# A change to a kernel

A Trainium2 kernel in Tile. Each change is traced through the code before it is run; then its result is given, and at the end why.

## The inputs

From the reference program:

~~~python
D_MODEL = 2048
BATCH = 1
SEQ = 256
DEPTH = 1
DEC_BATCH = 8
DEC_SEQ = 1
PAST_LEN = 2048
PAGE_SIZE = 128
HGRN_WIDTH = D_MODEL // 2
HGRN_HEAD_DIM = 128
HGRN_HEADS = HGRN_WIDTH // HGRN_HEAD_DIM
HGRN_CHUNK = 16
S5_WIDTH = D_MODEL - HGRN_WIDTH
S5_GROUP = 16
S5_GROUPS = S5_WIDTH // S5_GROUP
S5_STATE = 64
FFN_HIDDEN = -(-8 * D_MODEL // (3 * 256)) * 256
IN_PROJ_WIDTH = 4 * HGRN_WIDTH + S5_WIDTH + 2 * D_MODEL
RMS_EPS = 1e-6
kernel_name = 'hgrn2_s5_gated_hybrid_step'
_drawn_inputs = setup_inputs
def setup_inputs(seed: int = 0) -> dict:
    key = jax.random.key(seed)
    ks = jax.random.split(key, 26)
    nrm = jax.random.normal
    L, D, hw, sw = DEPTH, D_MODEL, HGRN_WIDTH, S5_WIDTH
    G, N, P = S5_GROUPS, S5_STATE, S5_GROUP
    inp = {}
    inp['x_prompt'] = nrm(ks[0], (BATCH, SEQ, D), jnp.float32)
    inp['x_sample'] = nrm(ks[1], (DEC_BATCH, DEC_SEQ, D), jnp.float32)
    inp['state_hgrn'] = 0.3 * nrm(ks[2], (L, DEC_BATCH, HGRN_HEADS, HGRN_HEAD_DIM, HGRN_HEAD_DIM), jnp.float32)
    inp['state_s5_re'] = 0.1 * nrm(ks[3], (L, DEC_BATCH, G, N), jnp.float32)
    inp['state_s5_im'] = 0.1 * nrm(ks[4], (L, DEC_BATCH, G, N), jnp.float32)
    inp['lb_logits'] = 0.1 * nrm(ks[5], (L + 1, hw), jnp.float32)
    inp['norm1_g'] = 1.0 + 0.02 * nrm(ks[6], (L, D), jnp.float32)
    inp['w_in'] = nrm(ks[7], (L, D, IN_PROJ_WIDTH), jnp.float32) * D ** -0.5
    inp['hgrn_norm_g'] = 1.0 + 0.02 * nrm(ks[8], (L, hw), jnp.float32)
    inp['s5_lam_re'] = -0.5 + 0.01 * nrm(ks[9], (L, G, N), jnp.float32)
    inp['s5_lam_im'] = (math.pi * jnp.arange(N, dtype=jnp.float32))[None, None, :] + 0.01 * nrm(ks[10], (L, G, N), jnp.float32)
    inp['s5_log_dt'] = jax.random.uniform(ks[11], (L, G), jnp.float32, math.log(1e-3), math.log(1e-1))
    inp['s5_B_re'] = nrm(ks[12], (L, G, N, P), jnp.float32) * (2 * P) ** -0.5
    inp['s5_B_im'] = nrm(ks[13], (L, G, N, P), jnp.float32) * (2 * P) ** -0.5
    inp['s5_C_re'] = nrm(ks[14], (L, G, P, N), jnp.float32) * N ** -0.5
    inp['s5_C_im'] = nrm(ks[15], (L, G, P, N), jnp.float32) * N ** -0.5
    inp['s5_D'] = nrm(ks[16], (L, sw), jnp.float32)
    inp['w_s5_glu'] = nrm(ks[17], (L, sw, 2 * sw), jnp.float32) * sw ** -0.5
    inp['w_proj_a'] = nrm(ks[18], (L, hw, D), jnp.float32) * hw ** -0.5
    inp['w_proj_b'] = nrm(ks[19], (L, sw, D), jnp.float32) * sw ** -0.5
    inp['w_out'] = nrm(ks[20], (L, D, D), jnp.float32) * D ** -0.5
    inp['norm2_g'] = 1.0 + 0.02 * nrm(ks[21], (L, D), jnp.float32)
    inp['w_ffn_up'] = nrm(ks[22], (L, D, 2 * FFN_HIDDEN), jnp.float32) * D ** -0.5
    inp['w_ffn_down'] = nrm(ks[23], (L, FFN_HIDDEN, D), jnp.float32) * FFN_HIDDEN ** -0.5
    inp['final_norm_g'] = 1.0 + 0.02 * nrm(ks[24], (D,), jnp.float32)
    return inp
def setup_inputs(seed=0):
    import zlib
    import numpy as np
    out = dict(_drawn_inputs(seed))
    spreads = {}
    factors = {'hgrn_norm_g': 8.0,
     's5_lam_re': 4.736,
     's5_C_re': 2.929,
     's5_C_im': 2.877,
     'norm2_g': 3.941,
     'final_norm_g': 2.819}
    for name, (base, spread) in spreads.items():
        noise = np.random.default_rng([zlib.crc32(name.encode()), seed]).standard_normal(out[name].shape)
        drawn = base * np.exp(spread * noise) if base else spread * noise
        out[name] = jnp.asarray(drawn.astype(out[name].dtype))
    for name, factor in factors.items():
        out[name] = (out[name] * factor).astype(out[name].dtype)
    return out
~~~

## The kernel

This version passes the check below. Parts that the changes do not touch are left out, as marked.

~~~python
import math
from contextlib import ExitStack
import concourse.bass as bass
import concourse.tile as tile
from concourse import mybir
from concourse._compat import with_exitstack
from concourse.masks import make_identity
F32 = mybir.dt.float32
F32R = mybir.dt.float32r
I32 = mybir.dt.int32
AF = mybir.ActivationFunctionType
ALU = mybir.AluOpType
MUL, ADD, SUB = ALU.mult, ALU.add, ALU.subtract
PSUM = bass.MemoryType.PSUM
DRAM = bass.MemoryType.DRAM
P = 128
D = 2048
NP = 256
NS = 8
NT = NP + NS
KD = D // P
HW = 1024
FF = 5632
NFF = FF // P
EPS = 1e-6
UK = 4
UN = 256
NRAW = 4
NSPL = 3
LATE = 130.0
# ... lines 31 to 37 stand in the diff
    t = ap.rearrange("p (n a) -> p a n", a=2) if len(ap.shape) == 2 else ap.rearrange("p j (n a) -> p j a n", a=2)
    return t
def lying(ap):
    return ap.rearrange("p (a n) -> p a n", a=2) if len(ap.shape) == 2 else ap.rearrange("p j (a n) -> p j a n", a=2)
def moving(ap):
    return ap.rearrange("p (a n) -> p n a", a=2)
def bc(ap, axis, n):
    shape = list(ap.shape)
    shape.insert(axis, n)
    return ap.unsqueeze(axis).broadcast_to(shape)
@with_exitstack
def hybrid_step(ctx: ExitStack, tc: tile.TileContext, x_prompt, x_sample, state_hgrn, state_s5_re,
                state_s5_im, lb_logits, norm1_g, w_in, hgrn_norm_g, s5_lam_re, s5_lam_im, s5_log_dt,
# ... lines 51 to 54 left out
    PE, V, S, G = nc.tensor, nc.vector, nc.scalar, nc.gpsimd
    ctx.enter_context(tc.manual_schedule())
    clk = {"pe": 0.0, "v": 0.0, "a": 0.0, "g": 0.0, "q": 0.0}
    st = {"dma": 0, "split": 0, "mm": 0, "slot": 0, "cur": None, "hurry": False, "table": None}
    wrote, read, rings, who = {}, {}, {}, {}
    def name_of(ap):
        t = ap.tensor
        n = t.name
        if n not in who:
            who[n] = None
            tag, meta = getattr(t, "tag", None), getattr(t, "tag_meta", None)
            bufs = getattr(meta, "bufs", None)
# ... lines 67 to 73 left out
    def run(e, ns, out, ins, late=0.0):
        t = clk[e]
        names = [name_of(a) for a in ins if isinstance(a, bass.AP)]
        o = name_of(out)
        for n in names:
            if not (e == "pe" and who[n] == "pe"):
                t = max(t, wrote.get(n, 0.0) + LATE)
        if who[o] != e:
            t = max(t, wrote.get(o, 0.0) + LATE)
        t = max(t, read.get(o, 0.0))
        t += ns
        clk[e] = t
        for n in names:
            read[n] = max(read.get(n, 0.0), t + late)
        wrote[o] = max(wrote.get(o, 0.0), t + late)
        who[o] = e
        if st["cur"]:
            st["cur"].done = max(st["cur"].done, t + late)
        return t
# ... lines 93 to 97 left out
    def tt(out, a, b, op):
        V.tensor_tensor(out, a, b, op=op)
        return run("v", 70 + 1.04 * size(out), out, (a, b))
    def stt(out, a, s, b, op0, op1):
        V.scalar_tensor_tensor(out, a, s, b, op0=op0, op1=op1)
        return run("v", 70 + 1.04 * size(out), out, (a, s, b))
    def ts(out, a, s1, s2=None, op0=MUL, op1=None):
        if op1 is None:
            V.tensor_scalar(out, a, s1, s2, op0=op0)
        else:
            V.tensor_scalar(out, a, s1, s2, op0=op0, op1=op1)
        return run("v", 70 + 0.6 * size(out), out, (a, s1, s2))
    def vcopy(out, a):
        V.tensor_copy(out, a)
        return run("v", 70 + 0.8 * size(out), out, (a,))
    def scan(out, a, b):
        V.tensor_tensor_scan(out, a, b, 0.0, op0=MUL, op1=ADD)
        return run("v", 70 + 1.04 * size(out), out, (a, b))
    def where(out, m, a):
        V.copy_predicated(out, m, a)
        return run("v", 70 + 1.04 * size(out), out, (out, m, a))
    def act(out, a, f=AF.Copy, **kw):
        S.activation(out, a, f, **kw)
        ns = 94 + 0.84 * size(out)
        if f not in (AF.Copy, AF.Square) and f != st["table"]:
            st["table"] = f
            ns += 1283
        return run("a", ns, out, (a, kw.get("scale"), kw.get("bias")))
    def mm(out, lhsT, rhs, start, stop):
        PE.matmul(out, lhsT, rhs, start=start, stop=stop)
        m = lhsT.shape[-1]
        run("pe", max(24, 0.7 * size(rhs)) if m <= 32 else max(214, 1.7 * size(rhs)), out, (lhsT, rhs))
    def tp(out, a, idn):
        PE.transpose(out, a, idn)
        run("pe", 109, out, (a, idn))
    def gdma(out, a):
        G.dma_start(out, a)
        run("g", 1000, out, (a,), 2500)
    const = ctx.enter_context(tc.tile_pool(name="const", bufs=1))
# ... lines 137 to 140 left out
    dram = ctx.enter_context(tc.tile_pool(name="dram", bufs=1, space=DRAM))
    accp = ctx.enter_context(tc.tile_pool(name="acc", bufs=2, space=PSUM))
    psp = ctx.enter_context(tc.tile_pool(name="ps", bufs=1, space=PSUM))
    free = {k: 0.0 for k in range(4)}
    class Bank:
# ... lines 146 to 149 left out
        def done(self):
            n = name_of(self.t)
            free[self.k] = max(read.get(n, 0.0), wrote.get(n, 0.0))
    def soon(t):
        return st["hurry"] or t <= clk["pe"] + SLACK
    def idle(n):
        return sum(soon(t) for t in free.values()) >= n
    def at_hand(*tiles):
        return all(soon(wrote.get(name_of(t), 0.0)) for t in tiles)
    def banks(n):
        return [Bank() for _ in range(n)]
# ... lines 161 to 171 left out
        for base in {"u": (4096,), "h": (1024, 3072, 2048, 0), "b": (7168,)}[what[0]]:
# ... lines 173 to 187 left out
    def load_to(n):
        while st["dma"] < min(n, len(wl)):
            i = st["dma"]
            k = wl[i].shape[1]
            t = wraw_p.tile([P, UK, UN], F32, tag="raw", name="raw")
            nc.sync.dma_start(t[:, :k], wl[i])
            run("q", 350 * k, t, (), 2000)
            raws[i] = (t, k)
            st["dma"] += 1
# ... lines 197 to 208 left out
        def __init__(self, gen, ahead=0.0):
# ... lines 210 to 226 left out
    def Task(gen, ahead=AHEAD):
        tasks.append(Side(gen, ahead))
    def push_evac(r):
        if hasattr(r, "send"):
            evacs.append(Side(r))
# ... lines 232 to 240 left out
    class X:
# ... lines 242 to 246 left out
        def split(self, a, b, src, scale=None, eng=None):
# ... lines 248 to 251 left out
        def upto(self, b, when):
            for c in range(self.ready, b):
                self.when[c] = when
            self.ready = b
# ... lines 256 to 276 left out
    def gemm(x, k, evac, half=None):
        acc = accp.tile([P, 2, 512], F32, tag="acc", name="acc")
        k0 = 0
        while k0 < k:
            i = st["mm"]
            load_to(i + NRAW + NSPL - 1)
            first = x.make is not None
            split_to(i + (2 if i and first else 1 if first else NSPL))
            advance_evacs()
            hi, lo, n = his.pop(i)
            x.made(k0 + n)
            split_to(i + (2 if first else 0))
            while x.ready < k0 + n:
                if not evac_step(True):
                    run_until(lambda: evacs or x.ready >= k0 + n)
            t = max([wrote[name_of(w)] for w in (hi, lo)] + [x.when[k0 + n - 1]]) + LATE
            if k0 == 0:
                t = max(t, read.get(name_of(acc), 0.0))
            clk["pe"] = max(clk["pe"], t)
            for j in range(2):
                o = acc[:, j, :NT]
                for q in range(n):
                    s = slice(P * j, P * j + P)
                    xhi, xlo = moving(x.hi[:, k0 + q]), moving(x.lo[:, k0 + q])
                    PE.matmul(o, hi[:, q, s], xhi, start=(k0 + q == 0), stop=False)
                    PE.matmul(o, hi[:, q, s], xlo, start=False, stop=False)
                    PE.matmul(o, lo[:, q, s], xhi, start=False, stop=(k0 + q == k - 1))
                clk["pe"] += 339 * n
                for w in (hi, lo):
                    read[name_of(w)] = clk["pe"]
                wrote[name_of(acc)] = clk["pe"]
                if first:
                    x.made(k0 + n + (j + 1) * (n if i == 0 else UK) // 2)
                else:
                    advance()
                if half and k0 + n == k:
                    half(acc[:, :, :NT], j)
            k0 += n
            st["mm"] += 1
        x.make = None
        if not half:
            st["ended"] = (evac, acc[:, :, :NT])
    def advance_evacs():
        if "ended" in st:
            evac, acc = st.pop("ended")
            push_evac(evac(acc))
# ... lines 323 to 325 left out
    def flat(t):
        return t.rearrange("p a c -> p (a c)")
    ident = const.tile([P, P], F32, name="ident")
    make_identity(nc, ident)
    ones = const.tile([P, P], F32, name="ones")
    V.memset(ones, 1.0)
    epst = const.tile([P, 1], F32, name="epst")
    V.memset(epst, EPS)
    warm = const.tile([P, 1], F32, name="warm")
    act(warm, epst, AF.Sqrt)
    gvec = const.tile([P, 80], F32, name="gvec")
# ... lines 337 to 342 stand in the diff
    def rsqrt_small(out, v, t):
        act(out, v, AF.Sqrt)
        V.reciprocal(out, out)
        tt(t, out, out, MUL)
# ... lines 347 to 438 stand in the diff
        pg, = banks(1)
        tp(pg.t[:, :64], gn, ident[:64, :64])
        yield 1
        vcopy(gvec[:, 16:80], pg.t[:, :64])
        pg.done()
        lt = const.tile([P, 4, 8], F32, name="lt")
        tt(lt[:, 0], gvec[:, 64:72], gvec[:, 72:80], ALU.max)
        tt(lt[:, 1], gvec[:, 64:72], lt[:, 0], SUB)
        tt(lt[:, 2], gvec[:, 72:80], lt[:, 0], SUB)
        act(lt[:, 1:3], lt[:, 1:3], AF.Exp)
        yield 2
        tt(lt[:, 3], lt[:, 1], lt[:, 2], ADD)
# ... lines 451 to 457 stand in the diff
    s5p = s5x.enter_context(tc.tile_pool(name="s5", bufs=1, side="right"))
    s5t = s5x.enter_context(tc.tile_pool(name="s5t", bufs=2, side="right"))
    V.memset(u_de[:, :, 0:3, 64:72], 0.0)
    u_st, u_done = {}, set()
    def small(shape, name):
        return s5p.tile(shape, F32, name=name)
    ext = [small([P, 4, 4, 2, 16], f"ext{k}") for k in range(2)]
    CA = [small([P, 4, 4, 2, 16], f"CA{k}") for k in range(2)]
    Kb = small([P, 3, P], "Kb")
    mk = small([P, 4, 64], "mk")
    E = [small([P, 4, 64], f"E{k}") for k in range(2)]
    H = [small([P, 4, 73], f"H{k}") for k in range(2)]
    gmask = small([P, 2], "gmask")
    for t in (*ext, *CA, Kb):
        G.memset(t, 0.0)
    V.memset(mk[:, :, 0], 0.0)
    for k in range(2):
        V.memset(H[k][:, :, 0], 0.0)
    rowg = small([P, 8], "rowg")
    G.memset(rowg, 0.0)
    G.affine_select(out=rowg, in_=rowg, compare_op=ALU.is_ge, fill=1.0, base=0, pattern=[[-16, 8]], channel_multiplier=1)
    def u_evac(p):
# ... lines 480 to 487 stand in the diff
                stack_u(p)
        return f
    def stack_u(p):
        v = s5t.tile([P, 2, 4, 72], F32, tag="ust", name="ust")
        for s in range(4):
            for n in range(2):
                gdma(v[32 * s:32 * s + 32, n], u_d[p][n, s].rearrange("(b q) c -> q b c", b=4))
        u_st[2 * p], u_st[2 * p + 1] = v[:, 0], v[:, 1]
    def own_exp(out, x, tmp):
# ... lines 497 to 499 left out
        ts(x, x, -88.0, 88.7, ALU.max, ALU.min)
        ts(t, x, 1.44269504088896341, magic, MUL, ADD)
        ts(n, t, magic, None, SUB)
        stt(r, n, -0.693359375, x, MUL, ADD)
        stt(r, n, 2.12194440e-4, r, MUL, ADD)
        ts(p, r, 1.9875691500e-4)
        yield 0
        for c in (1.3981999507e-3, 8.3334519073e-3, 4.1665795894e-2, 1.6666665459e-1, 5.0000001201e-1, 1.0):
            stt(p, p, c, r, ADD, MUL)
        yield 0
        ti = t.bitcast(I32)
        ts(ti, ti, 23, None, ALU.logical_shift_left)
        stt(out, p, 1.0, t, ADD, MUL)
    def sincos(s, c, th, tmp, itmp):
# ... lines 514 to 522 left out
        for k in (8.3321608736e-3, -1.6666654611e-1):
            stt(s, s, k, r2, ADD, MUL)
        stt(s, s, 1.0, r, ADD, MUL)
        yield 0
        ts(c, r2, 2.443315711809948e-5)
        for k in (-1.388731625493765e-3, 4.166664568298827e-2, -0.5):
            stt(c, c, k, r2, ADD, MUL)
        ts(c, c, 1.0, None, ADD)
        yield 0
        q = t.bitcast(I32)
        m, a, b = (itmp[:, k] for k in range(3))
        ts(m, q, 1, None, ALU.bitwise_and)
        vcopy(r, s)
        where(s, m, c)
        where(c, m, r)
        yield 0
        ts(a, q, 2, 30, ALU.bitwise_and, ALU.logical_shift_left)
        ts(b, q, 1, None, ALU.logical_shift_left)
        tt(b, b, q, ALU.bitwise_xor)
        ts(b, b, 2, 30, ALU.bitwise_and, ALU.logical_shift_left)
        tt(s.bitcast(I32), s.bitcast(I32), a, ALU.bitwise_xor)
        tt(c.bitcast(I32), c.bitcast(I32), b, ALU.bitwise_xor)
    def cmul(o_re, o_im, a_re, a_im, b_re, b_im, t1, t2):
        tt(t1, a_re, b_re, MUL)
        tt(t2, a_im, b_im, MUL)
        tt(o_re, t1, t2, SUB)
        tt(t1, a_re, b_im, MUL)
        tt(t2, a_im, b_re, MUL)
# ... lines 551 to 562 stand in the diff
        Cn = s5t.tile([P, 2, 64], F32, tag="Cn", name="Cn")
        for r, (b, c) in enumerate(((s5_B_re, s5_C_re), (s5_B_im, s5_C_im))):
            rows = b[0].rearrange("g n c -> (g n) c")[512 * nt:512 * nt + 512]
            gdma(Bs[:, r], rows.rearrange("(t p) c -> p t c", p=P))
            gdma(Cn[:, r], c[0].rearrange("g c n -> (g c) n")[P * nt:P * nt + P])
# ... lines 568 to 574 stand in the diff
        V.tensor_reduce(gmask[:, 0:1], rowg, axis=mybir.AxisListType.X, op=ADD)
        tp(pt.t[:, :96], pn, ident[:96, :96])
        for r in range(2):
            for a in range(2):
                tp(ph.t[:, r * 256 + a * 128:r * 256 + a * 128 + 128], h0n[:, r, a], ident)
        yield 2
        par = small([P, 3, 32], "par")
        vcopy(flat(par), pt.t[:, :96])
        lr, li, ld = (par[:, k] for k in range(3))
        h0 = small([P, 2, 8, 32], "h0")
        act(h0.rearrange("p r b t -> p (r b t)"), ph.t)
        pt.done()
        ph.done()
        tmp = small([P, 4, 32], "tmp")
        itmp = s5p.tile([P, 3, 32], I32, name="itmp")
        dt, mag, th, cs, sn = (small([P, 32], k) for k in ("dt", "mag", "th", "cs", "sn"))
# ... lines 591 to 598 left out
        Ap = [small([P, 32, 4], f"Ap{k}") for k in range(2)]
        V.memset(Ap[0][:, :, 0], 1.0)
        V.memset(Ap[1][:, :, 0], 0.0)
        t1, t2 = tmp[:, 0], tmp[:, 1]
# ... lines 603 to 668 left out
        cx = small([P, 2, 2, 64], "cx")
# ... lines 670 to 672 left out
        def four(k):
            return s5t.tile([P, 256], F32, tag=f"t{k}", name=f"t{k}")
        for nt in range(8):
# ... lines 676 to 790 left out
            xr, xi = four(1), four(3)
            scan(xr, flat(mk), flat(a1))
            scan(xi, flat(mk), flat(a3))
            xr, xi = (x.rearrange("p (t j) -> p t j", j=64) for x in (xr, xi))
            yield 0
            c1, c2 = (four(q).rearrange("p (t j) -> p t j", j=64) for q in (0, 2))
# ... lines 797 to 800 left out
            c1, c2 = (four(q).rearrange("p (t j) -> p t j", j=64) for q in (0, 2))
# ... lines 802 to 812 left out
            ud = u_de[:, nt]
            mm(yt[:, 0:216], Kb[:, 0], flat(ud[:, 0:3]), True, False)
            mm(yt[:, 72:216], Kb[:, 1], flat(ud[:, 0:2]), False, False)
            mm(yt[:, 144:216], Kb[:, 2], ud[:, 0], False, False)
            for s in range(4):
                for r in range(2):
                    for b in range(4):
                        j = s + 1 if s < 3 else 0
                        rhs = H[r][:, b, 0:72] if s < 3 else H[r][:, b, 1:73]
                        mm(yt[32 * b:32 * b + 32, 72 * s:72 * s + 72], CA[r][:, b, j].rearrange("p g c -> p (g c)"),
# ... lines 823 to 826 left out
            stt(flat(ud), flat(ud), s5d[:, nt:nt + 1], yt[:, 0:288], MUL, ADD)
            yb.done()
        u_done.add("y")
        yield 3
        while not idle(2):
            yield 1
        po, po2 = banks(2)
        for r in range(2):
            tp(po.t[0:32, r * P:r * P + P], hp[:, r], ident)
        for r in range(2):
            for a in range(2):
# ... lines 838 to 846 stand in the diff
        for r, (a, b) in enumerate(((re_prompt, re_sample), (im_prompt, im_sample))):
            gdma(a[0, 0].rearrange("(t g) n -> t (g n)", g=2), fo[:, r])
# ... lines 849 to 854 stand in the diff
    hp1 = hgx.enter_context(tc.tile_pool(name="hg1", bufs=1))
    hp2 = hgx.enter_context(tc.tile_pool(name="hg2", bufs=2))
# ... lines 857 to 870 stand in the diff
    V.memset(qz, 0.0)
    sel = hp1.tile([P, NS], F32, name="sel")
    tt(sel, ident[:, 0:NS], ident[:, 32:32 + NS], ADD)
    tt(sel, sel, ident[:, 64:64 + NS], ADD)
    tt(sel, sel, ident[:, 96:96 + NS], ADD)
    V.memset(q2[:, :, 0:4], 0.0)
    V.memset(k2[:, :, 4:8], 0.0)
    fa = hp1.tile([P, 4, 32], F32, name="fa")
    fr = hp1.tile([P, 4, 32], F32, name="fr")
    V.memset(fa, 0.0)
    V.memset(fr, 0.0)
    for lv, (k, r, a0, a1) in enumerate(((2, 1, 0, 0), (4, 2, 3, 4), (8, 4, 5, 8), (8, 0, 1, 8))):
        V.memset(fr[:, lv].rearrange("p (c k) -> p c k", k=k)[:, :, r], 1.0)
        if a1 > a0:
            V.memset(fa[:, lv].rearrange("p (c k) -> p c k", k=k)[:, :, a0:a1], 1.0)
    hd = [dict() for _ in range(4)]
    def og_evac(p):
        def f(acc):
            if p > 1:
                run_until(lambda: hd[p - 2].get("back", 0) == 2)
# ... lines 891 to 899 stand in the diff
    def f_evac(p):
        def g(acc):
            if p:
                run_until(lambda: "fk" in hd[p - 1])
# ... lines 904 to 910 stand in the diff
                    ts(f[:, j], sg[:, j], omlb[:, n:n + 1], lbt[:, n:n + 1], MUL, ADD)
                hd[p]["f"] = f
            return steps()
        return g
    def q_evac(p):
        def g(acc):
# ... lines 917 to 926 stand in the diff
        def g(acc):
# ... lines 928 to 934 stand in the diff
        d = hd[p]
        while "f" not in d or (p and "s1" not in hd[p - 1]):
            yield 1
        yield 1
        f = d["f"]
        sm = hp2.tile([P, 3, 2, NS], F32, tag="sm", name="sm")
        d["sm"] = sm
        k = hp1.tile([P, 2, NP], F32, tag="k", name="k")
        act(k, f[:, :, 0:NP], AF.Copy, scale=-1.0, bias=1.0)
        g = hp1.tile([P, 2, NP], F32, tag="g", name="g")
        act(g, f[:, :, 0:NP], AF.Ln)
        vcopy(sm[:, 0], f[:, :, NP:NT])
        ts(sm[:, 1], f[:, :, NP:NT], -1.0, 1.0, MUL, ADD)
        d["fk"] = True
        yield 1
        b = hp1.tile([P, 2, NP], F32, tag="b", name="b")
        scan(flat(b), smask, flat(g))
        e1, e2 = (hp1.tile([P, 2, NP], F32, tag=f"e{q}", name=f"e{q}") for q in range(1, 3))
        e3, e4 = g, b
        ch = lambda t: flat(t).rearrange("p (c t) -> p c t", t=16)
# ... lines 955 to 960 left out
        act(e3, g, AF.Exp, scale=-1.0)
# ... lines 962 to 1008 left out
        sc = hp1.tile([P, 4, P], F32, tag="sc", name="sc")
        while not idle(3):
            yield 1
        pkn, *pas = banks(3)
        for j in range(2):
            plv, pdg = pas[j].t[:, 0:2 * P], pas[j].t[:, 2 * P:4 * P]
            for m in range(2):
                c0 = t0 = m * P
                b = 2 * j + m
                tp(pkn.t[:, b * P:b * P + P], k3[:, b], ident)
                mm(pdg[:, c0:c0 + P], kd[:, j, t0:t0 + P], qd[:, j, t0:t0 + P], True, True)
                mm(plv[:, c0:c0 + P], k2f[:, b], q2f[:, b], True, False)
                for a in range(2):
                    mm(plv[64 * a:64 * a + 32, c0 + 64 * a + 32:c0 + 64 * a + 64], k1[:, 2 * b + a], q1[:, 2 * b + a],
                       False, False)
                for a in range(4):
                    s = t0 + 32 * a
                    mm(plv[32 * a:32 * a + 16, c0 + 32 * a + 16:c0 + 32 * a + 32], ku[:, j, s:s + 16],
                       qin[:, j, s + 16:s + 32], False, True)
                yield 1
        yield 1
        for j in range(2):
# ... lines 1031 to 1037 stand in the diff
        act(flat(knat), pkn.t)
        pkn.done()
        while "i" not in d:
            yield 1
        yield 2
        it = d["i"]
        while not idle(2):
            yield 1
        pin, pis = banks(2)
        for j in range(2):
            tp(pis.t[0:NS, j * P:j * P + P], it[:, j, NP:NT], ident)
        for j in range(2):
            for m in range(2):
                c0 = (2 * j + m) * P
                tp(pin.t[:, c0:c0 + P], it[:, j, m * P:m * P + P], ident)
        d["ix"] = True
        yield 2
        isn = hp1.tile([NS, 2 * P], F32, tag="isn", name="isn")
        act(isn, pis.t[0:NS, 0:2 * P])
        gdma(is_d[p], isn)
        d["is"] = True
        inat = hp1.tile([P, 4, P], F32, tag="inat", name="inat")
        act(flat(inat), pin.t)
        pin.done()
        pis.done()
# ... lines 1063 to 1080 left out
    def sample_task(p):
# ... lines 1082 to 1091 left out
        sm = d["sm"]
# ... lines 1093 to 1112 left out
    def back_task(p, j):
# ... lines 1114 to 1124 left out
        po, pm = banks(2)
        inat, sc, s1 = d["inat"], d["sc"], d["s1"]
        rows = pm.t[:, 2 * P + NS:3 * P + NS]
        for i in range(2):
            for b in range(4):
                m = 4 * i + b
                mm(rows[32 * b:32 * b + 32], qz[:, m], d[f"smp{j}"][:, m], i == 0, i == 1)
        o = po.t[:, 0:NT]
        mm(o[:, 0:P], inat[:, 2 * j], sc[:, 2 * j], True, True)
        mm(o[:, P:NP], inat[:, 2 * j + 1], sc[:, 2 * j + 1], True, False)
        mm(o[:, P:NP], s1[:, j], d["q3"][:, j], False, True)
        ro = hp1.tile([P, P], F32, tag="ro", name="ro")
        act(ro, rows)
        yield 1
        mm(o[:, NP:NT], ro, sel, True, True)
        yield 2
        o2 = hp1.tile([P, NT], F32, tag="o2", name="o2")
        act(o2, o, AF.Square)
        yield 2
        mm(pm.t[:, 0:NT], ones, o2, True, True)
        yield 2
        act(o2, pm.t[:, 0:NT], AF.Ln, scale=1.0 / P, bias=epst)
        act(o2, o2, AF.Exp, scale=-0.5)
        yield 1
        t = oaf[:, n]
        stt(t, o, hng[:, n:n + 1], o2, MUL, MUL)
        po.done()
        pm.done()
        tt(t, t, d["og"][:, j], MUL)
        d["back"] = d.get("back", 0) + 1
# ... lines 1155 to 1161 stand in the diff
        Task(front_task(p))
        for j in range(2):
            Task(back_task(p, j))
        Task(sample_task(p))
    tasks.append(tasks.pop(0))
    for what in TURN[1:]:
        for evac in {"u": (u_evac,), "h": (f_evac, og_evac, i_evac, q_evac), "b": (gb_evac,)}[what[0]]:
            gemm(h, KD, evac(int(what[1])))
# ... lines 1170 to 1172 left out
    mgx = ctx.enter_context(ExitStack())
    mg = mgx.enter_context(tc.tile_pool(name="mg", bufs=1))
    mg2 = mgx.enter_context(tc.tile_pool(name="mg2", bufs=2))
    part = mg.tile([P, KD, NT], F32, name="part")
    oa = X(mg.tile([P, 8, NT], F32R, name="oa_hi"), mg.tile([P, 8, NT], F32R, name="oa_lo"))
    def oa_evac():
        for n in range(0, 8, 2):
            yield from oa.split(n, n + 2, oaf[:, n:n + 2])
# ... lines 1181 to 1192 stand in the diff
        gemm(oa, 8, pa_evac(p, sga.pop(p)))
    gate_a(0)
    z = X(mg.tile([P, 8, NT], F32R, name="z_hi"), mg.tile([P, 8, NT], F32R, name="z_lo"))
    def z_task():
        while "y" not in u_done:
            yield 1
        for n in range(8):
            zt = mg2.tile([P, NT], F32, tag="zt", name="zt")
            act(zt[:, 0:NP].rearrange("p (c s) -> p s c", s=4), u_de[:, n, :, 0:64], AF.Gelu)
            act(zt[:, NP:NT], u_de[:, n, 3, 64:72], AF.Gelu)
# ... lines 1203 to 1205 left out
            z.upto(n + 1, tt(lo, halves(zt), hi.bitcast(F32), SUB))
            yield 0
    Task(z_task())
    for p in range(PA):
        pa_pair(p)
    run_until(lambda: "s5" in u_done)
    s5x.close()
    xtp = ctx.enter_context(tc.tile_pool(name="x2", bufs=1, side="right"))
# ... lines 1214 to 1246 stand in the diff
            tt(t, acc, sg, MUL)
            yield 1
            yield from ob.split(2 * p, 2 * p + 2, t)
        return f
    for p in range(4):
        sg = mg2.tile([P, 2, NT], F32, tag="sga", name="sga")
        gemm(z, 8, sig_evac(sg))
        gemm(z, 8, glu_evac(p, sg))
    for p in range(PA, 8):
        pa_pair(p)
    mgd = X(xa.tile([P, KD, NT], F32R, tag="xh", name="m_hi"), xa.tile([P, KD, NT], F32R, tag="xl", name="m_lo"))
    def pb_evac(p, sg):
        def f(acc):
            tt(sg, acc, sg, MUL)
            yield 1
            tt(sg, sg, part[:, 2 * p:2 * p + 2], ADD)
            yield 1
            yield from mgd.split(2 * p, 2 * p + 2, sg)
        return f
    for p in range(8):
        sg = mg2.tile([P, 2, NT], F32, tag="sga", name="sga")
        gdma(sg, sgb_d[p])
        gemm(ob, 8, pb_evac(p, sg))
# ... lines 1270 to 1275 left out
    fp2 = ctx.enter_context(tc.tile_pool(name="ffn2", bufs=2))
# ... lines 1277 to 1280 left out
    def sumsq(p):
        sq = fp2.tile([P, 2, NT], F32, tag="sq", name="sq")
# ... lines 1283 to 1287 left out
        def f(acc):
            q = slice(2 * p, 2 * p + 2)
            tt(x2[:, q], acc, x2[:, q], ADD)
            yield 1
            for n in (2 * p, 2 * p + 1):
                act(lying(x2g.hi[:, n]), halves(x2[:, n]), scale=g2[:, n:n + 1])
            yield 1
            for n in (2 * p, 2 * p + 1):
                stt(lying(x2g.lo[:, n]), halves(x2[:, n]), g2[:, n:n + 1], lying(x2g.hi[:, n]).bitcast(F32), MUL, SUB)
            x2g.upto(2 * p + 2, clk["v"])
            yield from sumsq(p)
# ... lines 1299 to 1316 left out
        def f(acc):
            t = fp2.tile([P, 2, NT], F32, tag="ft", name="ft")
            tt(t, acc, bc(rst, 1, 2), MUL)
            yield 1
            act(sl, t, AF.Silu)
        return f
    def up_evac(x, p, sl):
        def f(acc):
            t = fp2.tile([P, 2, NT], F32, tag="ft", name="ft")
            tt(t, acc, bc(rst, 1, 2), MUL)
            tt(t, t, sl, MUL)
            yield 1
            yield from x.split(2 * p, 2 * p + 2, t)
# ... lines 1330 to 1335 left out
    def last_evac(p):
        def f(acc):
            tt(x2[:, 2 * p:2 * p + 2], acc, x2[:, 2 * p:2 * p + 2], ADD)
            if p == 0:
                act(warm, epst, AF.Sqrt)
            yield 1
            yield from sumsq(p)
            xg = fp2.tile([P, 2, NT], F32, tag="sl", name="xg")
            for j in range(2):
                act(xg[:, j], x2[:, 2 * p + j], scale=gf[:, 2 * p + j:2 * p + j + 1])
            yield 2
            py, pys = banks(2)
            for j in range(2):
                turn(p, j, xg, py, pys)
            yield 2
            back(p, slice(0, 2), py, pys)
            py.done()
            pys.done()
        return f
    def turn(p, j, xg, py, pys):
        for m in range(2):
            tp(py.t[:, (2 * m + j) * P:(2 * m + j + 1) * P], xg[:, j, m * P:m * P + P], ident)
        tp(pys.t[0:NS, j * P:j * P + P], xg[:, j, NP:NT], ident)
    def back(p, js, py, pys):
        c0, c1 = UN * p + P * js.start, UN * p + P * js.stop
        act(ynp[:, :, c0:c1], py.t.rearrange("p (m x) -> p m x", m=2)[:, :, P * js.start:P * js.stop])
        vcopy(yns[:, c0:c1], pys.t[0:NS, P * js.start:P * js.stop])
    fr_ = fp.tile([P, 3, 4], F32, name="fr_")
    def last_half(acc, j):
        n = 14 + j
        if j == 0:
            flush()
            V.memset(fr_, 1.0)
            fin["xg"] = fp2.tile([P, 2, NT], F32, tag="sl", name="xg")
            fin["sq"] = fp2.tile([P, 2, NT], F32, tag="sq", name="sq")
            fin["b"] = banks(4)
        xg, sq, (pr, py, pys, py2) = fin["xg"], fin["sq"], fin["b"]
        tt(x2[:, n], acc[:, j], x2[:, n], ADD)
        act(sq[:, j], x2[:, n], AF.Square)
        act(xg[:, j], x2[:, n], scale=gf[:, n:n + 1])
        if j == 0:
# ... lines 1377 to 1383 stand in the diff
        turn(7, 0, xg, py, pys)
        back(7, slice(0, 1), py, pys)
        sums(sq[:, 1], False, True)
        ts(fr_[:, 0, 0:2], pr.t[:, 0:2], 1.0 / D, EPS, MUL, ADD)
        ts(fr_[0:NS, 0, 2:3], pr.t[0:NS, 2:3], 1.0 / D, EPS, MUL, ADD)
        rsqrt_small(fr_[:, 1], fr_[:, 0], fr_[:, 2])
        turn(7, 1, xg, py2, pys)
        back(7, slice(1, 2), py2, pys)
    for hf in range(2):
        fx = X(*ff)
        for p in range(11):
            sl = fp2.tile([P, 2, NT], F32, tag="sl", name="sl")
            gemm(x2g, KD, g_evac(sl))
            gemm(x2g, KD, up_evac(fx, p, sl))
        for p in range(8):
            gemm(fx, 22, last_evac(p) if hf else down_evac(p), last_half if hf and p == 7 else None)
    for q in range(4):
        s = slice(512 * q, 512 * q + 512)
        act(ynp[:, 0, s], ynp[:, 0, s], scale=fr_[:, 1, 0:1])
        ts(ynp[:, 1, s], ynp[:, 1, s], fr_[:, 1, 1:2])
        for m in range(2):
            nc.sync.dma_start(y_prompt[0, m * P:m * P + P, s], ynp[:, m, s])
    ts(yns, yns, fr_[0:NS, 1, 2:3])
    nc.sync.dma_start(y_sample[:, 0], yns)
_INS = ['x_prompt', 'x_sample', 'state_hgrn', 'state_s5_re', 'state_s5_im', 'lb_logits', 'norm1_g', 'w_in',
        'hgrn_norm_g', 's5_lam_re', 's5_lam_im', 's5_log_dt', 's5_B_re', 's5_B_im', 's5_C_re', 's5_C_im', 's5_D',
# ... lines 1410 to 1413 left out
def kernel(**inputs):
# ... lines 1415 to 1421 left out
    for name in _INS:
        a = _np.ascontiguousarray(inputs[name])
        arrays[f"in_{name}_dram"] = a
        args.append(nc.dram_tensor(f"in_{name}_dram", a.shape, _mybir.dt.from_np(a.dtype), kind="ExternalInput").ap())
    for i, (shape, dtype) in enumerate(_OUTS):
        dt = _mybir.dt.from_np(_np.dtype(dtype))
        args.append(nc.dram_tensor(f"out_{i}_dram", shape, dt, kind="ExternalOutput").ap())
# ... lines 1429 to 1432 left out
~~~

## The check

Each version is built for the chip and then run in the instruction-level simulator with its race detector on. The run must end, and the outputs must be finite and agree with the reference within bounds. A version can fail by a data race, a semaphore race, a deadlock, NaN or inf, wrong values, a read of memory that it has not written, or a refusal by the build. The simulator fills memory that was never written with NaN and refuses most reads of bytes that still belong to an earlier tile. Tile gives a tile its slot at its first write; tiles of one tag take their slots in the order in which the code first writes them, while other ready work may be reordered; a deadlock over slots is found when the kernel is built.

## Change 1, to the kernel above

~~~diff
--- before.py
+++ after.py
@@ -31,7 +31,7 @@
 SLACK = 0.0
 AHEAD = 2500.0
 AHEAD_S5 = 2500.0
-WARM = 36
+WARM = 10
 PA = 7
 TURN = "u0 u1 h0 u2 u3 h1 b0 h2 b1 h3 b2 b3 b4 b5 b6 b7".split()
 def halves(ap):
@@ -337,6 +337,7 @@
     lbt = const.tile([P, 8], F32, name="lbt")
     omlb = const.tile([P, 8], F32, name="omlb")
     sgb_d = dram.tile([8, P, 2, NT], F32, name="sgb_d")
+    x2_d = dram.tile([4, P, 4, NT], F32, name="x2_d")
     is_d = dram.tile([4, NS, 2 * P], F32, name="is_d")
     u_d = [dram.tile([2, 4, P, 72], F32, name=f"u_d{p}") for p in range(4)]
     h = X(xa.tile([P, KD, NT], F32R, tag="xh", name="h_hi"), xa.tile([P, KD, NT], F32R, tag="xl", name="h_lo"))
@@ -347,92 +348,87 @@
         tt(t, t, v, MUL)
         ts(t, t, -0.5, 1.5, MUL, ADD)
         tt(out, out, t, MUL)
-    blocks = [(0, P, x_prompt[0, 0:P]), (P, P, x_prompt[0, P:NP]), (NP, NS, x_sample[:, 0])]
+    rows = [(0, P), (P, P), (NP, NS)]
     mix = ctx.enter_context(ExitStack())
     mixp = mix.enter_context(tc.tile_pool(name="mix", bufs=1))
     u_de = mixp.tile([P, 8, 4, 72], F32, name="u_de")
     oaf = mixp.tile([P, 8, NT], F32, name="oaf")
     startx = ctx.enter_context(ExitStack())
     sp = startx.enter_context(tc.tile_pool(name="start", bufs=1))
-    xb = []
-    for o, n, src in blocks:
-        xb.append(sp.tile([n, D], F32, name=f"x{o}"))
-    nc.scalar.dma_start(xb[2], blocks[2][2])
-    for b in range(2):
-        for q in range(2):
-            nc.sync.dma_start(xb[b][:, q * 1024:(q + 1) * 1024], blocks[b][2][:, q * 1024:(q + 1) * 1024])
+    xp = sp.tile([P, 2, D], F32, name="xp")
+    xs = sp.tile([NS, D], F32, name="xs")
     gn1 = sp.tile([16, P], F32, name="gn1")
+    x2s = sp.tile([P, KD, NT], F32, name="x2s")
+    xrow = (xp[:, 0], xp[:, 1], xs)
+    clk["q"] = 1500.0
     nc.scalar.dma_start(gn1, norm1_g[0].rearrange("(c p) -> c p", p=P))
+    for c0, c1 in ((0, 512), (512, D)):
+        nc.scalar.dma_start(xs[:, c0:c1], x_sample[:, 0, c0:c1])
+    c0 = 0
+    for i, c1 in enumerate((256, 512, 1024, 1536, 2048)):
+        nc.sync.dma_start(xp[:, :, c0:c1], x_prompt[0].rearrange("(b p) d -> p b d", p=P)[:, :, c0:c1])
+        clk["q"] += 4.0 * (c1 - c0)
+        load_to(min(i + 1, 4))
+        c0 = c1
     gn = const.tile([64, P], F32, name="gn")
     r0 = 0
     for a, n in ((norm2_g[0], 16), (final_norm_g, 16), (hgrn_norm_g[0], 8), (s5_D[0], 8)):
         G.dma_start(gn[r0:r0 + n], a.rearrange("(c p) -> c p", p=P))
         r0 += n
     G.dma_start(gn[48:64], lb_logits.rearrange("a (c p) -> (a c) p", p=P))
-    clk["q"] = 10500.0
-    load_to(4)
     pw_, pg = banks(2)
-    def warm_up(n):
-        for _ in range(n):
-            mm(pw_.t[:, 0:P], ones, ones, True, True)
-    warm_up(WARM - 8)
+    for _ in range(WARM):
+        mm(pw_.t[:, 0:P], ones, ones, True, True)
     tp(pg.t[:, :16], gn1, ident[:16, :16])
-    warm_up(8)
+    vcopy(gvec[:, 0:16], pg.t[:, :16])
     pw_.done()
-    ss = sp.tile([P, 2, 3], F32, name="ss")
+    pg.done()
+    ss = const.tile([P, 2, 3], F32, name="ss")
+    rs = const.tile([P, 3], F32, name="rs")
+    rt = const.tile([P, 3], F32, name="rt")
+    rsb = const.tile([P, NT], F32, name="rsb")
     V.memset(ss, 0.5)
-    sq = sp.tile([P, 1024], F32, name="sq")
-    sq2 = sp.tile([P, 1024], F32, name="sq2")
-    def ssq_a(b, c0, c1, out):
-        n = blocks[b][1]
-        act(sq[:n, 0:c1 - c0], xb[b][:, c0:c1], AF.Square, accum_out=out[:n])
-    def ssq_v(b, c0, c1, out):
-        n = blocks[b][1]
-        V.scalar_tensor_tensor(sq2[:n, 0:c1 - c0], xb[b][:, c0:c1], 1.0, xb[b][:, c0:c1], op0=MUL, op1=MUL,
-                               accum_out=out[:n])
-    ssl = sp.tile([P, 1], F32, name="ssl")
-    rs = sp.tile([P, 3], F32, name="rs")
-    rt = sp.tile([P, 3], F32, name="rt")
-    def rows(b, a, c0, c1):
-        ts(xb[b][:, c0:c1], xb[b][:, c0:c1], rs[:blocks[b][1], a:a + 1])
-    ssq_a(2, 0, 1024, ss[:, 0, 1:2])
-    ssq_v(2, 1024, 2048, ss[:, 1, 1:2])
-    ssq_a(0, 0, 1024, ss[:, 0, 0:1])
-    ssq_v(0, 1024, 2048, ss[:, 1, 0:1])
-    tt(ss[:, 0, 0:2], ss[:, 0, 0:2], ss[:, 1, 0:2], ADD)
-    ts(ss[:, 0, 0:2], ss[:, 0, 0:2], 1.0 / D, EPS, MUL, ADD)
-    rsqrt_small(rs[:, 0:2], ss[:, 0, 0:2], rt[:, 0:2])
-    ssq_a(1, 0, 1024, ss[:, 0, 2:3])
-    rows(0, 0, 0, 512)
-    rows(2, 1, 0, 512)
-    ssq_v(1, 1024, 1536, ss[:, 1, 2:3])
-    ssq_a(1, 1536, 2048, ssl)
-    for c in range(512, 1536, 512):
-        act(xb[0][:, c:c + 512], xb[0][:, c:c + 512], scale=rs[:, 0:1])
-    stt(ss[:, 0, 2:3], ss[:, 0, 2:3], ssl, ss[:, 1, 2:3], ADD, ADD)
-    ts(ss[:, 0, 2:3], ss[:, 0, 2:3], 1.0 / D, EPS, MUL, ADD)
-    rsqrt_small(rs[:, 2:3], ss[:, 0, 2:3], rt[:, 2:3])
-    rows(1, 2, 0, 512)
-    vcopy(gvec[:, 0:16], pg.t[:, :16])
-    pg.done()
-    rows(2, 1, 512, 2048)
-    act(xb[0][:, 1536:], xb[0][:, 1536:], scale=rs[:, 0:1])
+    def sumsq1():
+        sq = sp.tile([P, 1024], F32, name="sq")
+        sq2 = sp.tile([P, 1024], F32, name="sq2")
+        for b, (_, n) in enumerate(rows):
+            act(sq[:n], xrow[b][:, 0:1024], AF.Square, accum_out=ss[:n, 0, b:b + 1])
+            V.scalar_tensor_tensor(sq2[:n], xrow[b][:, 1024:D], 1.0, xrow[b][:, 1024:D], op0=MUL, op1=MUL,
+                                   accum_out=ss[:n, 1, b:b + 1])
+            run("v", 1250, sq2, ())
+    def norm1_evac():
+        yield 1
+        tt(ss[:, 0], ss[:, 0], ss[:, 1], ADD)
+        ts(ss[:, 0], ss[:, 0], 1.0 / D, EPS, MUL, ADD)
+        rsqrt_small(rs, ss[:, 0], rt)
+        dg = s5t.tile([P, 256], F32, tag="t0", name="dg")
+        dg2 = s5t.tile([P, 256], F32, tag="t1", name="dg2")
+        for b in range(2):
+            ts(dg[:, P * b:P * b + P], ident, rs[:, b:b + 1])
+        ts(dg2[:, 0:NS], ident[:, 0:NS], rs[:, 2:3])
+        yield 1
+        pb, = banks(1)
+        mm(pb.t[:, 0:NP], ones, dg, True, True)
+        mm(pb.t[:, NP:NT], ones, dg2[:, 0:NS], True, True)
+        yield 1
+        vcopy(rsb, pb.t[:, :NT])
+        pb.done()
     def h_evac():
         for c in range(KD):
             px, = banks(1)
-            cc = slice(c * P, c * P + P)
-            for b, (o, n, _) in enumerate(blocks):
-                tp(px.t[:, o:o + n], xb[b][:, cc], ident[:n, :n])
+            for b, (o, n) in enumerate(rows):
+                tp(px.t[:, o:o + n], xrow[b][:, c * P:c * P + P], ident[:n, :n])
             hi, lo, src = lying(h.hi[:, c]), lying(h.lo[:, c]), halves(px.t[:, :NT])
             act(hi, src, scale=gvec[:, c:c + 1])
             stt(lo, src, gvec[:, c:c + 1], hi.bitcast(F32), MUL, SUB)
+            h.upto(c + 1, clk["v"])
+            (act if c % 2 else vcopy)(x2s[:, c], px.t[:, :NT])
             px.done()
-            h.upto(c + 1, clk["v"])
-            if c % 4 == 1 and c < 12:
-                rows(1, 2, 128 * c + 384, 128 * c + 896)
+            if c % 4 == 3:
+                gdma(x2_d[c // 4], x2s[:, c - 3:c + 1])
             yield
     for e in ("pe", "v", "a"):
-        clk[e] = 13000.0
+        clk[e] = 4500.0
     h.make = h_evac()
     def lb_evac():
         yield 1
@@ -451,7 +447,6 @@
         V.reciprocal(lt[:, 3], lt[:, 3])
         tt(lbt, lt[:, 1], lt[:, 3], MUL)
         ts(omlb, lbt, -1.0, 1.0, MUL, ADD)
-    push_evac(lb_evac())
     g2, gf = gvec[:, 16:32], gvec[:, 32:48]
     hng, s5d = gvec[:, 48:56], gvec[:, 56:64]
     s5x = ctx.enter_context(ExitStack())
@@ -480,8 +475,9 @@
         def f(acc):
             for j in range(2):
                 n = 2 * p + j
-                act(u_de[:, n, :, 0:64], acc[:, j, 0:NP].rearrange("p (c s) -> p s c", s=4))
-                act(u_de[:, n, 3, 64:72], acc[:, j, NP:NT])
+                four_ = lambda t: t.rearrange("p (c s) -> p s c", s=4)
+                tt(u_de[:, n, :, 0:64], four_(acc[:, j, 0:NP]), four_(rsb[:, 0:NP]), MUL)
+                tt(u_de[:, n, 3, 64:72], acc[:, j, NP:NT], rsb[:, NP:NT], MUL)
             gdma(u_d[p].rearrange("n s q c -> q n s c"), u_de[:, 2 * p:2 * p + 2])
             u_done.add(p)
             if p < 2:
@@ -551,12 +547,12 @@
         tt(o_im, t1, t2, ADD)
     pn = small([96, P], "pn")
     ld2 = small([96, 2], "ld2")
-    nc.scalar.dma_start(pn[0:32], s5_lam_re[0].rearrange("(t g) n -> t (g n)", g=2))
-    nc.scalar.dma_start(pn[32:64], s5_lam_im[0].rearrange("(t g) n -> t (g n)", g=2))
-    nc.scalar.dma_start(ld2[64:96], s5_log_dt[0].rearrange("(t g) -> t g", g=2))
+    gdma(pn[0:32], s5_lam_re[0].rearrange("(t g) n -> t (g n)", g=2))
+    gdma(pn[32:64], s5_lam_im[0].rearrange("(t g) n -> t (g n)", g=2))
+    gdma(ld2[64:96], s5_log_dt[0].rearrange("(t g) -> t g", g=2))
     h0n = small([P, 2, 2, P], "h0n")
     for r, a in enumerate((state_s5_re, state_s5_im)):
-        nc.scalar.dma_start(h0n[:, r], a[0].rearrange("b (t g) n -> (b t) (g n)", g=2).rearrange("(a p) x -> p a x", p=P))
+        gdma(h0n[:, r], a[0].rearrange("b (t g) n -> (b t) (g n)", g=2).rearrange("(a p) x -> p a x", p=P))
     BC = {}
     def load_bc(nt):
         Bs = s5t.tile([P, 2, 4, 16], F32, tag="Bs", name="Bs")
@@ -568,7 +564,7 @@
         BC[nt] = (Bs, Cn)
     def s5_task():
         load_bc(0)
-        while not idle(2):
+        while not (idle(2) and at_hand(pn, ld2, h0n)):
             yield 1
         pt, ph = banks(2)
         vcopy(pn[64:96].rearrange("t (g n) -> t g n", g=2), bc(ld2[64:96], 2, 64))
@@ -838,9 +834,9 @@
                 tp(po2.t[:, (2 * r + a) * P:(2 * r + a + 1) * P],
                    hs[:, r, 4 * a:4 * a + 4].rearrange("p b t -> p (b t)"), ident)
         yield 2
-        fo = small([32, 2, P], "fo")
+        fo = cx[0:32].rearrange("p r g n -> p r (g n)")
         fo2 = h0n
-        act(flat(fo), po.t[0:32, 0:256])
+        act(fo, po.t[0:32, 0:256].rearrange("p (r x) -> p r x", r=2))
         act(fo2.rearrange("p r a x -> p (r a x)"), po2.t)
         po.done()
         po2.done()
@@ -849,6 +845,9 @@
             gdma(b[0].rearrange("b (t g) n -> (b t) (g n)", g=2).rearrange("(a p) x -> p a x", p=P), fo2[:, r])
         u_done.add("s5")
     gemm(h, KD, u_evac(0))
+    sumsq1()
+    push_evac(norm1_evac())
+    push_evac(lb_evac())
     Task(s5_task(), AHEAD_S5)
     startx.close()
     hgx = ctx.enter_context(ExitStack())
@@ -857,14 +856,13 @@
     smask = hp1.tile([P, 512], F32, name="smask")
     V.memset(smask, 1.0)
     V.memset(smask.rearrange("p (c t) -> p c t", t=16)[:, :, 0], 0.0)
-    cmask = hp1.tile([P, 2, P], F32, name="cmask")
+    cmask = hp1.tile([P, P], F32, name="cmask")
     G.memset(cmask, 1.0)
-    G.affine_select(out=cmask, in_=cmask, compare_op=ALU.is_ge, fill=0.0, base=0, pattern=[[0, 2], [1, P]],
+    G.affine_select(out=cmask, in_=cmask, compare_op=ALU.is_ge, fill=0.0, base=0, pattern=[[1, P]],
                     channel_multiplier=-1)
-    for a in range(2):
-        cj = cmask[:, a].rearrange("p (j t) -> p j t", t=16)
-        G.affine_select(out=cj, in_=cj, compare_op=ALU.is_ge, fill=0.0, base=0, pattern=[[-16, 8], [0, 16]],
-                        channel_multiplier=1)
+    cj = cmask.rearrange("p (j t) -> p j t", t=16)
+    G.affine_select(out=cj, in_=cj, compare_op=ALU.is_ge, fill=0.0, base=0, pattern=[[-16, 8], [0, 16]],
+                    channel_multiplier=1)
     q2 = hp1.tile([P, 4, 8, 16], F32, name="q2")
     k2 = hp1.tile([P, 4, 8, 16], F32, name="k2")
     qz = hp1.tile([P, NS, 32], F32, name="qz")
@@ -891,9 +889,11 @@
             def steps():
                 sg = hp1.tile([P, 2, NT], F32, tag="sg", name="sg")
                 og = hp2.tile([P, 2, NT], F32, tag="ogs", name="ogs")
-                act(sg, acc, AF.Sigmoid)
+                tt(og, acc, bc(rsb, 1, 2), MUL)
                 yield 1
-                tt(og, acc, sg, MUL)
+                act(sg, og, AF.Sigmoid)
+                yield 1
+                tt(og, og, sg, MUL)
                 hd[p]["og"] = og
             return steps()
         return f
@@ -904,7 +904,9 @@
             def steps():
                 sg = hp1.tile([P, 2, NT], F32, tag="sg", name="sg")
                 f = hp1.tile([P, 2, NT], F32, tag="f", name="f")
-                act(sg, acc, AF.Sigmoid)
+                tt(sg, acc, bc(rsb, 1, 2), MUL)
+                yield 1
+                act(sg, sg, AF.Sigmoid)
                 yield 1
                 for j in range(2):
                     n = 2 * p + j
@@ -917,10 +919,12 @@
             d = hd[p]
             run_until(lambda: "e" in d)
             e1, e2 = d["e"]
-            qp = acc[:, :, 0:NP]
+            qt = hp1.tile([P, 2, NT], F32, tag="sg", name="sg")
+            qp = qt[:, :, 0:NP]
+            tt(qt, acc, bc(rsb, 1, 2), MUL)
             tt(e1, qp, e1, MUL)
             tt(e2, qp, e2, MUL)
-            vcopy(d["sm"][:, 2], acc[:, :, NP:NT])
+            vcopy(d["sm"][:, 2], qt[:, :, NP:NT])
             d["q"] = True
         return g
     def i_evac(p):
@@ -928,7 +932,7 @@
             if p:
                 run_until(lambda: "ix" in hd[p - 1])
             t = hp1.tile([P, 2, NT], F32, tag="i", name="i")
-            act(t, acc)
+            tt(t, acc, bc(rsb, 1, 2), MUL)
             hd[p]["i"] = t
         return g
     def front_task(p):
@@ -1031,7 +1035,8 @@
             sv = flat(sc[:, 2 * j:2 * j + 2])
             act(sv, pas[j].t[:, 0:2 * P])
             yield 1
-            where(sv, flat(cmask).bitcast(I32), pas[j].t[:, 2 * P:4 * P])
+            where(sc[:, 2 * j:2 * j + 2], bc(cmask.bitcast(I32), 1, 2),
+                  pas[j].t[:, 2 * P:4 * P].rearrange("p (m t) -> p m t", m=2))
             pas[j].done()
         d["sc"] = sc
         knat = hp1.tile([P, 4, P], F32, tag="knat", name="knat")
@@ -1155,7 +1160,9 @@
     def gb_evac(p):
         def f(acc):
             sg = hp2.tile([P, 2, NT], F32, tag="sgb", name="sgb")
-            act(sg, acc, AF.Sigmoid)
+            tt(sg, acc, bc(rsb, 1, 2), MUL)
+            yield 1
+            act(sg, sg, AF.Sigmoid)
             gdma(sgb_d[p], sg)
         return f
     for p in range(4):
@@ -1181,12 +1188,18 @@
     push_evac(oa_evac())
     def sig_evac(sg):
         return lambda acc: act(sg, acc, AF.Sigmoid)
+    def gate_evac(sg):
+        def f(acc):
+            tt(sg, acc, bc(rsb, 1, 2), MUL)
+            yield 1
+            act(sg, sg, AF.Sigmoid)
+        return f
     def pa_evac(p, sg):
         return lambda acc: tt(part[:, 2 * p:2 * p + 2], acc, sg, MUL)
     sga = {}
     def gate_a(p):
         sga[p] = mg2.tile([P, 2, NT], F32, tag="sga", name="sga")
-        gemm(h, KD, sig_evac(sga[p]))
+        gemm(h, KD, gate_evac(sga[p]))
     def pa_pair(p):
         if p < 7:
             gate_a(p + 1)
@@ -1214,33 +1227,9 @@
     x2 = xtp.tile([P, KD, NT], F32, name="x2")
     obx = ctx.enter_context(ExitStack())
     obp = obx.enter_context(tc.tile_pool(name="ob", bufs=1, side="right"))
-    xrp = obx.enter_context(tc.tile_pool(name="xr", bufs=2, side="right"))
     ob = X(obp.tile([P, 8, NT], F32R, name="ob_hi"), obp.tile([P, 8, NT], F32R, name="ob_lo"))
-    def x_task():
-        def load(q):
-            xr = xrp.tile([P, 3, UN], F32, tag="xr", name="xr")
-            for b, (o, n, src) in enumerate(blocks):
-                gdma(xr[:n, b], src[:, q * UN:(q + 1) * UN])
-            return xr
-        ahead = [load(0)]
-        for q in range(8):
-            if q < 7:
-                ahead.append(load(q + 1))
-            yield 2
-            xr = ahead.pop(0)
-            while not at_hand(xr):
-                yield 1
-            for j in range(2):
-                c = 2 * q + j
-                while not idle(1):
-                    yield 1
-                px, = banks(1)
-                for b, (o, n, _) in enumerate(blocks):
-                    tp(px.t[:, o:o + n], xr[:n, b, j * P:j * P + P], ident[:n, :n])
-                yield 1
-                act(x2[:, c], px.t[:, :NT])
-                px.done()
-    Task(x_task())
+    for q in range(4):
+        gdma(x2[:, 4 * q:4 * q + 4], x2_d[q])
     def glu_evac(p, sg):
         def f(acc):
             t = mg2.tile([P, 2, NT], F32, tag="zo", name="zo")
@@ -1377,7 +1366,7 @@
             return
         def sums(t, start, stop):
             for b in (2, 0, 1):
-                o, m, _ = blocks[b]
+                o, m = rows[b]
                 mm(pr.t[0:m, b:b + 1], t[:, o:o + m], ones[:, 0:1], start and b == 2, stop and b == 1)
         sums(sqa, True, False)
         sums(sq[:, 0], False, False)
~~~

### Trace

1. Hunks in order.
 - WARM becomes 10.
 - `x2_d` is a new DRAM tile, [4, P, 4, NT].
 - The start block is rewritten. Rows land in `xp`/`xs`; the copy `x2s` and the const tile `rsb` are new, and `ss`, `rs`, `rt` move to `const`; `sumsq1`, `norm1_evac` and a new `h_evac` appear.
 - The push of `lb_evac` moves.
 - `u_evac` multiplies by `rsb`.
 - Small S5 loads move to GpSimd, with `at_hand`.
 - `fo` becomes a view of `cx`.
 - After the first gemm come `sumsq1`, then two pushes.
 - `cmask` shrinks to [P, P].
 - `og`, `f`, `q`, `i`, `gb` and gate evacuations multiply by `rsb`; `q` takes tag `sg`.
 - `where` gets a broadcast mask.
 - `x_task` and pool `xr` go; `x2` is loaded from `x2_d`.
 - `sums` uses `rows`.

2. Start loads. `x_prompt[0].rearrange("(b p) d -> p b d")` with 256 rows gives b = 2, matching `xp` [P, 2, D]. The column pieces 0-256, 256-512, 512-1024, 1024-1536 and 1536-2048 cover all 2048 columns. `xs` is loaded by two DMAs, 0-512 and 512-2048. Every byte later transposed is written.

3. `h_evac`. Column c = 0 transposes `xp[:, 0, 0:128]`, `xp[:, 1, 0:128]` and `xs[:, 0:128]` to PSUM columns 0-127, 128-255 and 256-263. This is 264 fp32, or 1056 bytes, within one 2 KiB bank. `hi` and `lo` read it, then `x2s[:, c]` is filled before `px.done()`. At c = 3, 7, 11 and 15 `gdma(x2_d[c // 4], x2s[:, c - 3:c + 1])` stores [P, 4, 264]. The last c is 15, so all four blocks are written. GpSimd issues the DMA from SBUF and touches no PSUM.

4. Does scaling after the product keep the mathematics? The product contracts over features, and 1/rms depends on the token alone. A gemm output column t multiplied by `rsb[:, t]` is therefore the normalised result. `norm1_evac` forms diagonals of `rs` and sums them with `ones`, giving rs[t] on all partitions. `dg2[:, 0:NS]` has eight columns from `rs[:, 2:3]`. Partitions 8-127 of column 2 of `ss` hold 0.5 from the memset, so they are finite; their diagonal entries are zero. The values close.

5. The two matmuls into `pb.t` both start with `True`, on columns 0:256 and 256:264 of one bank. The second clears the written-bits, not the data, as the Trainium skill's PSUM page says, and nothing accumulates afterwards. The first result stays readable.

6. Who writes `rsb` before its first reader? The only write is `vcopy(rsb, pb.t[:, :NT])` in `norm1_evac`, a generator with `yield 1` before its first instruction and two more yields before the copy. It is queued by `push_evac(norm1_evac())` after `gemm(h, KD, u_evac(0))`. Python creates the generator and executes none of its body at that call; `push_evac` shows `evacs.append(Side(r))`.

7. When does the first reader run? The first gemm ends with `st["ended"] = (evac, acc[:, :, :NT])`. The next gemm is u1. Its first trip calls `load_to`, `split_to`, then `advance_evacs()`. That function first does `evac, acc = st.pop("ended")` and `push_evac(evac(acc))`. The argument is evaluated immediately. `f` of `u_evac` has no `yield`; it is printed whole, from `def f(acc):` to `stack_u(p)`. So `tt(u_de[:, 0, :, 0:64], four_(acc...), four_(rsb[:, 0:NP]), MUL)` is emitted there.

8. Could anything between drive `norm1_evac` to its end? Top-level code between the pushes and gemm u1 is `Task(...)`, `startx.close()`, pool and mask setup, function definitions and the four-pair `Task` loop. No printed line calls `advance`, `run_until`, `flush` or `evac_step`. The bodies of `split_to`, `Side` and the rest of the evacuation helpers are left out, as are three lines after the pop; the latter come too late in any case. On the printed order, Vector receives the `rsb` multiply before the copy that fills `rsb`.

9. Can the scheduler repair that order? Dependencies follow the trace: the read comes first, so the later copy becomes write-after-read. `rsb` lies in `const` and has no earlier memset; its slot has never been written. `u_evac(0)` has no `run_until` of the kind `q_evac` uses with `"e" in d`. The previous version needed none, because its `act(u_de..., acc...)` read only the accumulator. The result is a read of unwritten memory.

10. Remaining evacuations. `f_evac` and the others come after several gemms, when the queue has moved. In `q_evac`, `qt` uses the one-slot tag `sg`. Would it block behind `og_evac`, whose last `tt(og, og, sg, MUL)` may still be queued on Vector? The gemm for `i` lies between, with sixteen K tiles and evacuation steps at each group. The printed lines make completion likely, though no explicit wait proves it.

11. `sumsq1` reads `xp` and `xs` before `startx.close()`. `ss` outputs cover b = 0, 1, 2 with n = 128, 128, 8. The pool's release follows these accessors.

12. `where` has output [P, 2, P], mask `bc(cmask.bitcast(I32), 1, 2)` as [P, 2, P] and data [P, 2, P]. Shapes agree. The diagonals use the same mask for both halves, as the old two-copy tile did.

13. `fo = cx[0:32]...` is [32, 2, 128], and the `act` input is 256 columns viewed as [32, 2, 128]. The `h0n` reuse is unchanged. `x2` gets blocks 0-3 from `x2_d`, written long before; the DRAM tile carries the dependency. `rows` inside `back_task` and `load_bc` is local, so `sums` still sees the list of pairs.

14. Space. `x2s` adds 16 × 264 × 4 = 16,896 bytes to the start pool, while `xr` and one mask half go. The total at that point cannot be formed from printed lines.

15. Weighing. The ordering in steps 6-9 is met on the second gemm and does not depend on timing: the first `u_de` evacuation is traced before `rsb` has a writer. Only an unseen helper that drains the queue early would alter it. The tag `sg` order is a lesser possibility. The forecast is a read of never-written `rsb`.

Verdict before the run: it reads memory that it has not written, or goes out of bounds (chance of passing: 35 in 100).

### Result

The version read memory that it had not written, or went out of bounds.

~~~text
RuntimeError: Attempt to read data for sbuf tensor rsb_154 (id: 29) accessed memory that's uninitialized
~~~

## Trying a fix

Steps 6 to 9 found this fault: the message's `rsb_154` is the tile `rsb`, read uninitialised by `u_evac(0)` before the queued `norm1_evac` emits its copy. The repair can make the evacuation push that generator to its copy first, as `gemm` does for `x.ready` with `evac_step(True)`.

~~~diff
--- before.py
+++ after.py
@@ -414,4 +414,5 @@
         vcopy(rsb, pb.t[:, :NT])
         pb.done()
+        u_done.add("rs")
     def h_evac():
         for c in range(KD):
@@ -474,4 +475,6 @@
     def u_evac(p):
         def f(acc):
+            while "rs" not in u_done:
+                evac_step(True)
             for j in range(2):
                 n = 2 * p + j
~~~

The copy into `rsb` is now emitted before any `u_de` multiply, and no tile is added. The body of `evac_step` is left out, so that it forces a waiting generator onward is likely, from its use in `gemm`. The risks left are a fault hidden behind the first read, the one-slot tag `sg`, and the generator form of `gb_evac` near the close of its pool. A pass is more likely than not. Chance of passing: 77 in 100.

The patched version passed the check.

The pass confirms that the copy into `rsb` is emitted before the first `u_de` multiply; the patched version was not run on a chip. The patch cures the fault. That `evac_step(True)` forces the generator onward was a guess at left-out lines, and the run bears it out. The patch gives up the freedom to emit the products of gemm u1 before the norm steps are done. Returning a generator from `f`, queued behind `norm1_evac`, is another place to mend; that the queue steps its generators in order rests on left-out lines.

## Why change 1 failed

A read gets an edge from a write traced before it; a write traced later becomes the one that waits. The rule comes from the tracing of dependencies in the order of the code. Before the change the plain `f` needed only the accumulator, since the rows were normalised before they were transposed for the gemm. On a chip the multiply would take whatever bytes lay in `rsb`, so the `u` values would be scaled wrongly (not run).

The trace in hindsight. The forecast was right, and steps 6 to 9 decided it. The result settles the doubt in step 8 about left-out helpers: none drained `norm1_evac` early enough. Step 10 left open whether `qt` on the one-slot tag `sg` can come before the end of `og_evac`; the patched version keeps those lines and passes the check. Step 14 formed no total; the patch allocates nothing, and the patched version builds.

To carry over. When a change makes callbacks depend on a value produced by a queued generator, check for each callback whether it is itself queued behind that generator or runs at the call, and find the first read of the value in emission order.
